# A change to a kernel

A Trainium2 kernel in Tile for eight cores. Each change is traced through the code before it is run; then its result is given, and at the end why.

## The inputs

From the reference program:

~~~python
D_MODEL = 1024
BATCH = 1
SEQ = 2048
DEPTH = 1
HEAD_DIM = 64
N_HEADS_A = 8
N_KV_A = 2
N_HEADS_B = 8
D_A = N_HEADS_A * HEAD_DIM
D_KV_A = N_KV_A * HEAD_DIM
D_B = N_HEADS_B * HEAD_DIM
D_MIX = D_A + D_B
D_IN = D_A + 2 * D_KV_A + 3 * D_B
D_FF = 4 * D_MODEL
D_PLE = 256
GRID_W = 64
ROPE_THETA = 10000.0
ROPE_HALF = HEAD_DIM // 2
Q_BLOCK = 128
DILATED_PATTERNS = ((128, 1), (512, 4), (2048, 16))
N_BUCKETS = 32
MAX_DISTANCE = 1024
EPS = 1e-6
NEG_BIG = -1e30
kernel_name = "hymba_axial_gqa_dilated_swa_encoder_layer"
_drawn_inputs = setup_float32
def setup_float32(seed: int = 0) -> dict:
    key = jax.random.key(0)
    ks = jax.random.split(key, 20)
    nrm = lambda k, shape, scale: jax.random.normal(k, shape, jnp.float32) * scale
    gain = lambda k, shape: 1.0 + 0.05 * jax.random.normal(k, shape, jnp.float32)
    return {
        "x": nrm(ks[0], (BATCH, SEQ, D_MODEL), 1.0),
        "p": nrm(ks[1], (DEPTH, BATCH, SEQ, D_PLE), 1.0),
        "w_in": nrm(ks[2], (DEPTH, D_MODEL, D_IN), D_MODEL ** -0.5),
        "g_attn_pre": gain(ks[3], (DEPTH, D_MODEL)),
        "g_q": gain(ks[4], (DEPTH, HEAD_DIM)),
        "g_k": gain(ks[5], (DEPTH, HEAD_DIM)),
        "g_out_a": gain(ks[6], (DEPTH, D_A)),
        "g_out_b": gain(ks[7], (DEPTH, D_B)),
        "w_out": nrm(ks[8], (DEPTH, D_MIX, D_MODEL), D_MIX ** -0.5),
        "g_attn_post": gain(ks[9], (DEPTH, D_MODEL)),
        "rel_bias": nrm(ks[10], (N_BUCKETS, N_HEADS_B), 0.5),
        "g_mlp_pre": gain(ks[11], (DEPTH, D_MODEL)),
        "w_ff1": nrm(ks[12], (DEPTH, D_MODEL, D_FF), D_MODEL ** -0.5),
        "w_ff2": nrm(ks[13], (DEPTH, D_FF, D_MODEL), D_FF ** -0.5),
        "g_mlp_post": gain(ks[14], (DEPTH, D_MODEL)),
        "g_ple": gain(ks[15], (DEPTH, D_MODEL)),
        "w_ple_gate": nrm(ks[16], (DEPTH, D_MODEL, D_MODEL), D_MODEL ** -0.5),
        "w_ple_proj": nrm(ks[17], (DEPTH, D_PLE, D_MODEL), D_PLE ** -0.5),
    }
def setup_float32(seed=0):
    import zlib
    import numpy as np
    out = dict(_drawn_inputs(seed))
    spreads = {}
    factors = {'g_ple': 23.875}
    for name, (base, spread) in spreads.items():
        noise = np.random.default_rng([zlib.crc32(name.encode()), seed]).standard_normal(out[name].shape)
        drawn = base * np.exp(spread * noise) if base else spread * noise
        out[name] = __import__('jax').numpy.asarray(drawn.astype(out[name].dtype))
    for name, factor in factors.items():
        out[name] = (out[name] * factor).astype(out[name].dtype)
    return out
def setup_inputs():
    return {k: jnp.asarray(v).astype(jnp.bfloat16) for k, v in setup_float32(0).items()}
~~~

## The kernel

This version passes the check below. Parts that the changes do not touch are left out, as marked.

~~~python
import contextlib
import math
import ml_dtypes
import numpy as np
import concourse.bass as bass
from concourse import mybir
from concourse.libnrt import PhysicalAddress
from concourse.replica_groups import get_dma_mask_from_physical, logical_to_physical_core_id
BF = mybir.dt.bfloat16
F32 = mybir.dt.float32
ACT = mybir.ActivationFunctionType
ALU = mybir.AluOpType
AX = mybir.AxisListType
GROUPS = [list(range(8))]
EPS = 1e-6
def input_shard_spec():
    own = ("core_a", "core_b", "hbm")
    return {"x": (None, own, None), "p": (None, None, own, None)}
def _bucket(rel):
    rel = np.asarray(rel)
    n = np.abs(rel)
    f = np.float32
    large = 8 + (
        np.log(np.maximum(n, 8).astype(f) / f(8)) / f(math.log(1024 / 8)) * f(8)
    ).astype(np.int32)
    large = np.minimum(large, 15)
    return np.where(rel > 0, 16, 0) + np.where(n < 8, n, large)
def _bias_select():
    sel = np.zeros((32, 1024), np.float32)
    def put(col, d, w):
        if w:
            sel[_bucket(d), col] = w
    for i in range(383):
        d = 191 - i
# ... lines 35 to 38 left out
    for i in range(255):
        d = 127 - i
        if 16 < abs(d) <= 64:
            put(768 + i, 16 * d, 1)
    return sel
def _all_distances():
    d = np.arange(4096) - 2047
    return (_bucket(d)[None, :] == np.arange(32)[:, None]).astype(np.float32)
def _multiplicity():
    d = np.arange(3968)[None, :] - 1920 - np.arange(128)[:, None]
    n = np.abs(d)
    return ((n <= 64) * 1.0 + (n <= 256) * (d % 4 == 0) + (n <= 1024) * (d % 16 == 0)).astype(np.float32)
def _rope():
    t = np.arange(2048)
    inv = (10000.0 ** (-np.arange(16, dtype=np.float32) / 16)).astype(np.float32)
    ang = np.concatenate(
        [(t // 64)[:, None] * inv, (t % 64)[:, None] * inv], axis=-1
    ).astype(np.float32)
    tab = 8 * np.concatenate([np.cos(ang), np.sin(ang)], -1)
    tab = tab.reshape(16, 128, 64).transpose(1, 0, 2).reshape(128, 1024)
    return np.ascontiguousarray(tab).astype(ml_dtypes.bfloat16)
def kernel(tc, ins, outs):
    nc = tc.nc
    out = outs[0]
    x = ins["x"]
    dve, act, gps, pe, sp = nc.vector, nc.scalar, nc.gpsimd, nc.tensor, nc.sync
    c_ident = nc.inline_tensor(np.eye(128).astype(ml_dtypes.bfloat16), name="c_ident")
    c_sel = nc.inline_tensor(_bias_select().astype(ml_dtypes.bfloat16), name="c_sel")
# ... lines 67 to 70 left out
    T2 = range(2)
    with contextlib.ExitStack() as es:
        es.enter_context(tc.manual_schedule())
        const = es.enter_context(tc.tile_pool(name="const", bufs=1))
        ps = es.enter_context(tc.psum_pool(name="ps", bufs=1))
        dram = es.enter_context(tc.tile_pool(name="dram", bufs=1, space=bass.MemoryType.DRAM))
        small = es.enter_context(tc.tile_pool(name="small", bufs=4))
        ffw = es.enter_context(tc.tile_pool(name="ffw", bufs=1))
        def bank(tag, shape, dtype=F32):
            return ps.tile(shape, dtype, tag=tag, name=tag, bufs=1)
        def unit(shape, dtype=F32):
            return ps.tile(shape, dtype, tag="u", name="u", bufs=2)
        def w16(name):
            return ffw.tile([128, 8, 1024], BF, tag="w16", name=name, bufs=5)
        es_att = contextlib.ExitStack()
        att = es_att.enter_context(tc.tile_pool(name="att", bufs=1, side="right"))
        es_proj = contextlib.ExitStack()
        early = es_proj.enter_context(tc.tile_pool(name="early", bufs=1))
        work = es_proj.enter_context(tc.tile_pool(name="work", bufs=2))
        w_in = ins["w_in"][0].rearrange("(k p) c -> p k c", p=128)
        xo = const.tile([128, 2, 1024], BF, name="xo")
        for t in T2:
            sp.dma_start(out=xo[:, t, :], in_=x[0, 128 * t : 128 * t + 128, :])
        w_kv = early.tile([128, 8, 256], BF, name="w_kv")
        sp.dma_start(out=w_kv[:], in_=w_in[:, :, 512:768])
        gcol = const.tile([128, 3, 8], BF, name="gcol")
        act.dma_start(out=gcol[:, 2], in_=ins["g_attn_pre"][0].rearrange("(k p) -> p k", p=128))
        ident = const.tile([128, 128], BF, name="ident")
        act.dma_start(out=ident[:], in_=c_ident[:, :])
        pid = sp.partition_id()
        gqk = early.tile([128, 2, 64], BF, name="gqk")
        act.dma_start(out=gqk[:, 0], in_=ins["g_q"][0].partition_broadcast(128))
        act.dma_start(out=gqk[:, 1], in_=ins["g_k"][0].partition_broadcast(128))
        rown = early.tile([128, 2, 64], BF, name="rown")
        sp.dma_start(out=rown[:].rearrange("p t c -> p (t c)"), in_=c_rope[:, bass.ds(pid * 128, 128)])
        w_sb = early.tile([128, 8, 256], BF, name="w_sb")
        cols = [pid * 64, pid * 64 + 1792, pid * 64 + 768, pid * 64 + 1280]
        for j in T2:
            sp.dma_start(out=w_sb[:, :, j * 64 : j * 64 + 64], in_=w_in[:, :, bass.ds(cols[j], 64)])
        rope = early.tile([128, 16, 64], BF, name="rope")
        idle = early.tile([128, 512], BF, name="idle")
        dve.memset(idle[:], 0.0)
        def warm(n, cols):
            o = bank("b", [128, 512])
            for _ in range(n):
                pe.matmul(o[:, 0:cols], lhsT=idle[:, 0:128], rhs=idle[:, 0:cols], start=True, stop=True)
        warm(10, 512)
        eps1 = const.tile([128, 2], F32, name="eps1")
        dve.memset(eps1[:, 0:1], EPS)
        dve.memset(eps1[:, 1:2], 64 * EPS)
        mhalf = const.tile([128, 1], F32, name="mhalf")
        dve.memset(mhalf[:], -0.5)
        def rsqrt(dst, src, bias):
            act.activation(out=dst, in_=src, func=ACT.Ln, bias=bias)
            act.activation(out=dst, in_=dst, func=ACT.Exp, scale=-0.5)
        kv_all = att.tile([128, 8, 260], BF, name="kv_all")
        kbz = att.tile([128, 2048], BF, name="kbz")
        qkb = att.tile([128, 2048], BF, name="qkb")
        vb = att.tile([128, 16, 66], BF, name="vb")
        dve.memset(kbz[64:128, :], 0.0)
        dve.memset(vb[:, :, 64:66], 1.0)
        gpre = const.tile([128, 8], F32, name="gpre")
        dve.tensor_copy(out=gpre[:], in_=gcol[:, 2])
        def rope_tables(eng, t1, t2, src, which, n):
            g = gqk[:, which : which + 1, :]
            for h in T2:
                eng.tensor_mul(
                    out=t1[:, :, 32 * h : 32 * h + 32], in0=src[:, :, 0:32],
                    in1=g[:, :, 32 * h : 32 * h + 32].to_broadcast([128, n, 32]),
                )
            eng.tensor_mul(
                out=t2[:, :, 0:32], in0=src[:, :, 32:64], in1=gneg[:, which : which + 1, :].to_broadcast([128, n, 32])
            )
            eng.tensor_mul(out=t2[:, :, 32:64], in0=src[:, :, 32:64], in1=g[:, :, 0:32].to_broadcast([128, n, 32]))
        def norm_rope(v, t1, t2, shape, tag):
            sq = work.tile([128, *shape, 64], BF, name="sq" + tag)
            dve.tensor_mul(out=sq[:], in0=v, in1=v)
            s2 = small.tile([128, *shape], F32, name="s2" + tag)
# ... lines 149 to 151 left out
            a = work.tile([128, *shape, 64], BF, name="ra" + tag)
            b = work.tile([128, *shape, 64], BF, name="rb" + tag)
            e = (slice(None),) * (1 + len(shape))
            lo, hi = (*e, slice(0, 32)), (*e, slice(32, 64))
            dve.tensor_mul(out=a[:], in0=v, in1=t1)
            dve.tensor_mul(out=b[lo], in0=v[hi], in1=t2[lo])
            dve.tensor_mul(out=b[hi], in0=v[lo], in1=t2[hi])
            dve.tensor_add(out=a[:], in0=a[:], in1=b[:])
            dve.tensor_mul(out=v, in0=a[:], in1=s2[:].unsqueeze(len(shape) + 1).to_broadcast([128, *shape, 64]))
        xT_own = [[early.tile([128, 4, 128], BF, name=f"xT_own{t}{e}") for e in T2] for t in T2]
        xT_all = [[early.tile([128, 8, 4, 128], BF, name=f"xT_all{t}{e}") for e in T2] for t in T2]
        kv_own = early.tile([128, 8, 260], BF, name="kv_own")
        v_own = kv_own[:, :, 128:260].rearrange("p s (t c) -> p s t c", t=2)
        dve.memset(v_own[:, :, :, 64:66], 1.0)
        qds = [early.tile([128, 4, 192], BF, name=f"qd{i}") for i in T2]
        for qd in qds:
            gps.memset(qd[:], 0.0)
        kv = bank("a", [128, 2, 256])
        cc = es_proj.enter_context(
            tc.collective(
# ... lines 172 to 174 left out
        def gather_x(t, e):
            dst = xT_all[t][e][:].rearrange("p r k c -> p r (k c)")
            sem = cc.sems[2 * t + e]
            inc = cc.remote_dma_broadcast_einops(
                dst, xT_own[t][e][:].rearrange("p k c -> p (k c)"), remote_sem=sem, repeat="R p f -> S p R f"
            )
            cc.wait_inc(sem, inc, acquire=[dst])
        xn, tps = [], []
        for t in T2:
            xn.append(work.tile([128, 1024], BF, name="xn"))
            ss = small.tile([128, 1], F32, name="ss")
            act.activation(out=xn[t][:], in_=xo[:, t, :], func=ACT.Square, scale=1 / 32, accum_out=ss[:])
            rsqrt(ss[:], ss[:], eps1[:, 0:1])
            dve.tensor_scalar_mul(xn[t][:], xo[:, t, :], ss[:])
            tps.append([unit([128, 4, 128], BF) if t else bank("cd"[e], [128, 4, 128], BF) for e in T2])
            for k in range(8):
                pe.transpose(tps[t][k // 4][:, k % 4, :], xn[t][:, k * 128 : k * 128 + 128], ident[:])
            warm(3, 512)
            dve.tensor_tensor(
                out=xT_own[t][0][:], in0=tps[t][0][:], in1=gpre[:, 0:4].unsqueeze(2).to_broadcast([128, 4, 128]),
                op=ALU.mult,
            )
# ... lines 197 to 201 left out
            else:
                dve.tensor_tensor(
                    out=xT_own[t][1][:], in0=tps[t][1][:],
                    in1=gpre[:, 4:8].unsqueeze(2).to_broadcast([128, 4, 128]), op=ALU.mult,
                )
                gather_x(0, 0)
                gather_x(0, 1)
        sc_a = const.tile([128, 1], F32, name="sc_a")
        gmax = small.tile([128, 2], F32, name="gmax")
        dve.tensor_reduce(out=gmax[:], in_=gqk[:], axis=AX.X, op=ALU.max, apply_absolute_value=True)
        dve.tensor_mul(out=sc_a[:], in0=gmax[:, 0:1], in1=gmax[:, 1:2])
        dve.tensor_scalar(out=sc_a[:], in0=sc_a[:], scalar1=70 / 8, scalar2=0.125, op0=ALU.is_le, op1=ALU.mult)
        gneg = early.tile([128, 2, 32], BF, name="gneg")
        dve.tensor_scalar_mul(gneg[:], gqk[:, :, 32:64], -1.0)
        tk = early.tile([128, 2, 2, 64], BF, name="tk")
        rope_tables(dve, tk[:, 0], tk[:, 1], rown[:], 1, 2)
        t1q = early.tile([128, 16, 64], BF, name="t1q")
        t2q = early.tile([128, 16, 64], BF, name="t2q")
# ... lines 220 to 224 left out
        passed = dram.tile([1, 2], BF, name="passed")
        sp.dma_start(out=passed[:], in_=xT_own[0][1][0:1, 0, 0:2])
        sp.dma_start(out=rope[:].rearrange("p t c -> p (t c)"), in_=c_rope[:, :])
        for j in (2, 3):
            sp.dma_start(out=w_sb[:, :, j * 64 : j * 64 + 64], in_=w_in[:, :, bass.ds(cols[j], 64)])
        rb = early.tile([32, 1], BF, name="rb")
        sp.dma_start(out=rb[:], in_=ins["rel_bias"][:, bass.ds(pid, 1)])
        sel = early.tile([32, 1024], BF, name="sel")
        sp.dma_start(out=sel[:], in_=c_sel[:, :])
        warm(8, 512)
        kvs = work.tile([128, 2, 2, 64], BF, name="kvs", bufs=1)
# ... lines 236 to 238 left out
        norm_rope(
            kvs[:], tk[:, 0].unsqueeze(1).to_broadcast([128, 2, 2, 64]),
            tk[:, 1].unsqueeze(1).to_broadcast([128, 2, 2, 64]), [2, 2], "k",
        )
        for h in T2:
            act.copy(
                out=v_own[:, 4 * h : 4 * h + 4, :, 0:64],
                in_=kv[:, :, 128 + 64 * h : 192 + 64 * h].unsqueeze(1).to_broadcast([128, 4, 2, 64]),
            )
        for hh in T2:
            tkk = bank("bc"[hh], [128, 128], BF)
            pe.transpose(tkk[:], kvs[:, hh].rearrange("p t c -> p (t c)"), ident[:])
            (act.copy if hh else dve.tensor_copy)(
                out=kv_own[:, 4 * hh : 4 * hh + 4, 0:128], in_=tkk[:].unsqueeze(1).to_broadcast([128, 4, 128])
            )
        inc = cc.remote_dma_broadcast_einops(
# ... lines 255 to 260 left out
        ys = [const.tile([128, 8, 128], BF, name=f"ys{t}") for t in T2]
        yr = [const.tile([128, 8, 128], BF, name=f"yr{t}") for t in T2]
        vdram = dram.tile([2048, 66], BF, name="vdram")
        vdv = vdram[:].rearrange("(r t p) c -> t p r c", t=2, p=128)
        def project(g, tags):
            t, r0 = g // 2, 4 * (g % 2)
            xt = xT_all[t]
            tiles = slice(2 * r0 + t, 2 * r0 + t + 7, 2)
            st = {}
            def natural(k):
                if k == 0:
                    st["pq"] = bank(tags[0], [128, 4, 128])
                for j in range(4):
                    pe.matmul(
                        st["pq"][:, j, :], lhsT=xt[k // 4][:, r0 + j, k % 4, :], rhs=w_sb[:, k, 0:128],
                        start=k == 0 and j == 0, stop=False, skip_group_check=True,
                    )
                if k == 7:
                    q = qds[g % 2][:, :, 64:128]
                    dve.tensor_copy(out=q, in_=st["pq"][:, :, 0:64])
                    act.copy(out=vb[:, tiles, 0:64], in_=st["pq"][:, :, 64:128])
                    sp.dma_start(out=vdv[t][:, r0 : r0 + 4, :], in_=vb[:, tiles, :])
                    norm_rope(q, t1q[:, tiles], t2q[:, tiles], [4], "q")
            def transposed_proj(k):
                if k == 0:
                    st["pb"] = bank("a", [128, 4, 128])
                pe.matmul(
                    st["pb"][:].rearrange("p r c -> p (r c)"), lhsT=w_sb[:, k, 128:256],
                    rhs=xt[k // 4][:, r0 : r0 + 4, k % 4, :], start=k == 0, stop=k == 7,
                )
                if k == 7:
                    cols = qkb[:].rearrange("p (r t c) -> t p r c", r=8, t=2)[t][:, r0 : r0 + 4, :]
                    dve.tensor_copy(out=cols, in_=st["pb"][:])
                    dve.tensor_mul(out=sqb[:, 4 * g : 4 * g + 4], in0=cols, in1=cols)
                    sp.dma_start(
                        out=kbz[0:64, :].rearrange("p (r t c) -> t p r c", r=8, t=2)[t][:, r0 : r0 + 4, :],
                        in_=cols[64:128],
                    )
            def queries():
                tq = bank(tags[1], [128, 2, 4, 128], BF)
                for z in T2:
                    for j in range(4):
                        pe.transpose(tq[:, z, j, :], qds[g % 2][:, j, 64 - 64 * z : 192 - 64 * z], ident[:])
                qas[g] = att.tile([128, 2, 4, 128], BF, name="qa", bufs=4)
                dve.tensor_copy(out=qas[g][:], in_=tq[:])
            return (
                [lambda k=k: natural(k) for k in range(8)], [lambda k=k: transposed_proj(k) for k in range(8)], [queries]
            )
        LAG = 2
        pipe = []
        def step(scores, weights, *fill):
            scores()
            pipe.append(weights)
            if len(pipe) > LAG:
                pipe.pop(0)()
            for f in fill:
                f()
        def drain(*fill):
            pipe.pop(0)()
            for f in fill:
                f()
        def mixer_a(g):
            t, r0 = g // 2, 4 * (g % 2)
            st = {}
            def scores(kp):
                s = unit([128, 2, 512])
                for e in T2:
                    pe.matmul(
                        s[:, e, :], lhsT=kv_all[:, kp, 0:128],
                        rhs=qas[g][:, e].rearrange("p a c -> p (a c)"), start=True, stop=True,
                    )
                st[kp] = att.tile([128, 2, 512], BF, name="pt", bufs=3)
                act.activation(out=st[kp][:], in_=s[:], func=ACT.Exp, scale=sc_a[:, 0:1])
            def weights(kp):
                if kp == 0:
                    st["o"] = bank("cd"[g % 2], [128, 4, 66])
                oa = st["o"]
                for e in T2:
                    j = 2 * kp + e
                    for i in range(4):
                        pe.matmul(
                            oa[:, i, 0:65], lhsT=st[kp][:, e, 128 * i : 128 * i + 128], rhs=kv_all[:, kp, 128 + 66 * e : 193 + 66 * e],
                            start=j == 0 and i == 0, stop=False, skip_group_check=True,
                        )
                if kp == 7:
                    rd = small.tile([128, 4], F32, name="rda")
                    dve.reciprocal(out=rd[:], in_=oa[:, :, 64])
                    y = ys[t][:, r0 : r0 + 4, 0:64]
                    if t:
                        dve.tensor_scalar_mul(rd[:], rd[:], safe[:, 0:1])
                    dve.tensor_mul(out=y, in0=oa[:, :, 0:64], in1=rd[:].unsqueeze(2).to_broadcast([128, 4, 64]))
                    if t:
                        dve.tensor_add(out=y, in0=y, in1=ya_safe[:, r0 : r0 + 4])
            return [((lambda k=k: scores(k)), (lambda k=k: weights(k))) for k in range(8)]
        half = early.tile([128, 2], BF, name="half")
        gps.memset(half[:], 0.0)
        gps.memset(half[0:64, 0:1], 1.0)
        gps.memset(half[64:128, 1:2], 1.0)
        sqb = w_kv[:].rearrange("p k (a c) -> p (k a) c", a=2)
        sc_b = const.tile([128, 1], F32, name="sc_b")
        safe = const.tile([128, 1], F32, name="safe")
        unsafe = const.tile([1, 1], mybir.dt.int32, name="unsafe")
        n2max = small.tile([128, 2], BF, name="n2max")
        lim = small.tile([128, 2], F32, name="lim")
        def norms_b():
            n2 = bank("b", [128, 16, 2])
            for j in range(16):
                pe.matmul(n2[:, j, :], lhsT=sqb[:, j, :], rhs=half[:], start=True, stop=True)
            dve.tensor_reduce(out=n2max[:], in_=n2[:].rearrange("p j s -> p s j"), axis=AX.X, op=ALU.max)
        def bound_b():
            m = bank("b", [128, 3, 128])
            for i in T2:
                pe.matmul(
                    m[:, i, :], lhsT=n2max[:, i : i + 1].to_broadcast([128, 128]), rhs=ident[:], start=True, stop=True
                )
            pe.matmul(
                m[:, 2, 0:32], lhsT=rb[:].to_broadcast([32, 128]), rhs=ident[0:32, 0:32], start=True, stop=True
            )
            bmax = small.tile([128, 1], F32, name="bmax")
            dve.tensor_reduce(out=lim[:], in_=m[:, 0:2, :], axis=AX.X, op=ALU.max)
            dve.tensor_reduce(
                out=bmax[:], in_=m[:, 2, 0:32], axis=AX.X, op=ALU.max, apply_absolute_value=True
            )
            dve.tensor_mul(out=sc_b[:], in0=lim[:, 0:1], in1=lim[:, 1:2])
            dve.tensor_scalar(
                out=sc_b[:], in0=sc_b[:], scalar1=float((8 * 50) ** 2), scalar2=0.125, op0=ALU.is_le, op1=ALU.mult
            )
            dve.scalar_tensor_tensor(sc_b[:], bmax[:], 20.0, sc_b[:], ALU.is_le, ALU.mult)
            dve.tensor_scalar(out=safe[:], in0=sc_a[:], scalar1=sc_b[:, 0:1], scalar2=64.0, op0=ALU.mult, op1=ALU.mult)
            dve.tensor_scalar(
                out=unsafe[:], in0=safe[0:1, :], scalar1=-1.0, scalar2=1.0, op0=ALU.mult, op1=ALU.add
            )
        qas = [None] * 4
        p0, p1, p2, p3 = project(0, "bc"), project(1, "dd"), project(2, "bd"), project(3, "bb")
        for f in p0[0] + p0[1] + p1[0] + p0[2]:
            f()
        eb = early.tile([32, 1], BF, name="eb")
        dve.tensor_scalar_min(eb[:], rb[:], 20.0)
        act.activation(out=eb[:], in_=eb[:], func=ACT.Exp)
        mrow = rope[:].rearrange("p a b -> p (a b)")
        mp = unit([128, 1024])
        for hh in T2:
            pe.matmul(
                mp[:, hh * 512 : hh * 512 + 512], lhsT=eb[:].to_broadcast([32, 128]), rhs=sel[:, hh * 512 : hh * 512 + 512],
                start=True, stop=True,
            )
        dve.tensor_copy(out=mrow, in_=mp[:])
        mdram = dram.tile([128, 1024], BF, name="mdram")
        bdram = dram.tile([128, 4096], BF, name="bdram")
        sp.dma_start(out=mdram[:], in_=mrow)
        m1 = att.tile([128, 4, 256], BF, name="m1")
        m2 = att.tile([128, 4, 256], BF, name="m2")
        m3 = att.tile([128, 128], BF, name="m3")
        md = mdram[:]
        sp.dma_start(out=m1[:], in_=bass.AP(md.tensor, md.offset + 127, [[1023, 128], [0, 4], [1, 256]]))
        sp.dma_start(out=m2[:], in_=bass.AP(md.tensor, md.offset + 384 + 127, [[1023, 128], [0, 4], [1, 256]]))
        sp.dma_start(out=m3[:], in_=bass.AP(md.tensor, md.offset + 768 + 127, [[1023, 128], [1, 128]]))
        w_out = w16("w_out")
        wo = ins["w_out"][0]
        sp.dma_start(out=w_out[0:64], in_=wo[0:512, :].rearrange("(h p) d -> p h d", p=64))
        sp.dma_start(out=w_out[64:128], in_=wo[512:1024, :].rearrange("(h p) d -> p h d", p=64))
        f1 = ins["w_ff1"][0].rearrange("(k p) f -> p k f", p=128)
        w_ff1 = []
        def load_ff1(c):
            w_ff1.append(w16("w_ff1"))
            for e in T2:
                sp.dma_start(
                    out=w_ff1[c][:, 4 * e : 4 * e + 4, :], in_=f1[:, 4 * e : 4 * e + 4, c * 1024 : c * 1024 + 1024]
                )
        fill = p1[1] + p1[2] + p2[0] + p2[1] + p2[2] + p3[0] + p3[1] + p3[2] + [norms_b, bound_b]
        a0, a1 = mixer_a(0), mixer_a(1)
        for n, u in enumerate(a0 + a1[:4]):
            step(*u, *fill[4 * n : 4 * n + 4])
        es_proj.close()
        es_b = contextlib.ExitStack()
        attb = es_b.enter_context(tc.tile_pool(name="attb", bufs=1, side="right"))
        v2 = attb.tile([128, 4, 4, 66], BF, name="v2")
        v3 = attb.tile([128, 16, 66], BF, name="v3")
        vv = vdram[:].rearrange("(j p r) c -> r p j c", p=128, r=4)
        for rr in range(4):
            sp.dma_start(out=v2[:, rr], in_=vv[rr])
        sp.dma_start(out=v3[:], in_=vdram[:].rearrange("(p r) c -> p r c", r=16))
        go = const.tile([128, 8], BF, name="go")
        sp.dma_start(out=go[0:64], in_=ins["g_out_a"][0].rearrange("(h p) -> p h", p=64))
        sp.dma_start(out=go[64:128], in_=ins["g_out_b"][0].rearrange("(h p) -> p h", p=64))
        sp.dma_start(out=gcol[:, 0], in_=ins["g_mlp_pre"][0].rearrange("(k p) -> p k", p=128))
        sp.dma_start(out=gcol[:, 1], in_=ins["g_ple"][0].rearrange("(k p) -> p k", p=128))
        grow = const.tile([128, 2, 1024], BF, name="grow")
        sp.dma_start(out=grow[:, 0], in_=ins["g_attn_post"][0].partition_broadcast(128))
        sp.dma_start(out=grow[:, 1], in_=ins["g_mlp_post"][0].partition_broadcast(128))
        for c in range(3):
            load_ff1(c)
        for u in a1[4:]:
            step(*u)
        ob = []
        started = [False] * 4
        def pv(v, pt, lo, n, step):
            if not ob:
                ob.extend(bank(t, [65, 512]) for t in "abcd")
            c0 = 0
            while c0 < n:
                t0 = lo + c0 * step
                b = t0 // 512
                m = min(n - c0, -(-((b + 1) * 512 - t0) // step))
                o = t0 - 512 * b
                pe.matmul(
                    ob[b][:, o : o + (m - 1) * step + 1 : step], lhsT=v, rhs=pt[:, c0 : c0 + m],
                    start=not started[b], stop=False, skip_group_check=True,
                )
                started[b] = True
                c0 += m
        def band(k_of, q_of, v_of, n_of, m, step_):
            lim = [n_of(j) for j in range(4)]
            st = {}
            def scores():
                s = unit([128, 4, 256])
                pt = st["pt"] = att.tile([128, 4, 256], BF, name="pt", bufs=3)
                for j, (a0, a1) in enumerate(lim):
                    q0 = q_of(j) + step_ * a0
                    pe.matmul(
                        s[:, j, a0:a1], lhsT=kbz[:, k_of(j) : k_of(j) + 127 * step_ + 1 : step_],
                        rhs=qkb[:, q0 : q0 + step_ * (a1 - a0 - 1) + 1 : step_], start=True, stop=True,
                    )
                f = slice(lim[0][0], 768 + lim[3][1])
                sf, pf, mf = (z[:].rearrange("p a b -> p (a b)") for z in (s, pt, m))
                act.activation(out=pf[:, f], in_=sf[:, f], func=ACT.Exp, scale=sc_b[:, 0:1])
                dve.tensor_mul(out=pf[:, f], in0=pf[:, f], in1=mf[:, f])
            def weights():
                for j, (a0, a1) in enumerate(lim):
                    pv(v_of(j), st["pt"][:, j, a0:a1], q_of(j) + step_ * a0, a1 - a0, step_)
            return scores, weights
        def comb(u):
            st = {}
            def scores():
                s = unit([128, 8, 128])
                pt = st["pt"] = att.tile([128, 8, 128], BF, name="pt", bufs=3)
                for jj in range(8):
                    rr = 8 * u + jj
                    pe.matmul(
                        s[:, jj, :], lhsT=kbz[:, rr : rr + 2033 : 16], rhs=qkb[:, rr : rr + 2033 : 16],
                        start=True, stop=True,
                    )
                act.activation(out=pt[:], in_=s[:], func=ACT.Exp, scale=sc_b[:, 0:1])
                dve.tensor_mul(out=pt[:], in0=pt[:], in1=m3[:].unsqueeze(1).to_broadcast([128, 8, 128]))
            def weights():
                for jj in range(8):
                    rr = 8 * u + jj
                    pv(v3[:, rr, 0:65], st["pt"][:, jj, :], rr, 128, 16)
            return scores, weights
        units_b = [
            band(
                lambda j, u=u: 512 * u + 128 * j, lambda j, u=u: 512 * u + 128 * j - 64,
                lambda j, u=u: vb[:, 4 * u + j, 0:65],
                lambda j, u=u: (64 if 4 * u + j == 0 else 0, 192 if 4 * u + j == 15 else 256), m1, 1,
            )
            for u in range(4)
        ]
        units_b += [
            band(
                lambda j, r=r: r + 512 * j, lambda j, r=r: r + 512 * j - 256, lambda j, r=r: v2[:, r, j, 0:65],
                lambda j: (64 if j == 0 else 0, 192 if j == 3 else 256), m2, 4,
            )
            for r in range(4)
# ... lines 524 to 527 left out
        obs = attb.tile([65, 2048], BF, name="obs")
        def finish_b1():
            for b in (2, 0, 1, 3):
                dve.tensor_copy(out=obs[:, 512 * b : 512 * b + 512], in_=ob[b][:])
        def finish_b2(hh):
            tb = bank("ab"[hh], [128, 4, 2, 66], BF)
            for i in range(8):
                c0 = 1024 * hh + 128 * i
                pe.transpose(tb[:, i // 2, i % 2, 0:65], obs[:, c0 : c0 + 128], ident[0:65, 0:65])
            rd = small.tile([128, 4, 2], F32, name="rd")
            dve.reciprocal(out=rd[:], in_=tb[:, :, :, 64])
            for t in T2:
                dve.tensor_mul(
                    out=ys[t][:, 4 * hh : 4 * hh + 4, 64:128], in0=tb[:, :, t, 0:64],
                    in1=rd[:, :, t : t + 1].to_broadcast([128, 4, 64]),
                )
        late = es.enter_context(tc.tile_pool(name="late", bufs=1, reuse_waits="tile"))
        work = es.enter_context(tc.tile_pool(name="work2", bufs=2, reuse_waits="tile"))
        def mean_sq(src, n, dst, on_dve=False):
            junk = work.tile([128, 1024], BF, name="junk", bufs=1)
            j = junk[:, 0 : int(np.prod(src.shape[1:]))]
            if len(src.shape) == 3:
                j = j.rearrange("p (a b) -> p a b", a=src.shape[1])
            if on_dve:
                dve.scalar_tensor_tensor(j, src, 1 / n, src, ALU.mult, ALU.mult, accum_out=dst)
            else:
                act.activation(out=j, in_=src, func=ACT.Square, scale=n**-0.5, accum_out=dst)
        def transposed(dst, src, tag, g, e):
            tp = bank(tag, [128, 4, 128], BF)
            for k in range(4):
                pe.transpose(tp[:, k, :], src[:, 512 * e + 128 * k : 512 * e + 128 * k + 128], ident[:])
            dve.tensor_tensor(
                out=dst[:], in0=tp[:], in1=g[:, 4 * e : 4 * e + 4].unsqueeze(2).to_broadcast([128, 4, 128]),
                op=ALU.mult,
            )
        def mm512(o, lhsT, w, ks, n, c):
            for k in ks:
                pe.matmul(
                    o, lhsT=lhsT(k), rhs=w(k)[:, 512 * c : 512 * c + 512], start=k == 0, stop=k == n - 1
                )
        def residual_stats(st, o, c, g):
            if c == 0:
                st["v"] = small.tile([128, 2], F32, name="v")
                st["og"] = work.tile([128, 1024], F32, name="og")
            mean_sq(o[:], 1024, st["v"][:, c : c + 1])
            dve.tensor_mul(
                out=st["og"][:, 512 * c : 512 * c + 512], in0=o[:], in1=grow[:, g, 512 * c : 512 * c + 512]
            )
        def residual_sum(st, g, bias, res, dst):
            v = st["v"]
            dve.scalar_tensor_tensor(v[:, 0:1], v[:, 0:1], bias, v[:, 1:2], ALU.add, ALU.add)
            gps.tensor_tensor(out=v[:, 0:1], in0=v[:, 0:1], in1=mhalf[:], op=ALU.pow)
            c0, c1 = slice(0, 512), slice(512, 1024)
            dve.scalar_tensor_tensor(dst[:, c0], st["og"][:, c0], v[:, 0:1], res[:, c0], ALU.mult, ALU.add)
            scaled = work.tile([128, 512], BF, name="scaled", bufs=1)
            act.activation(out=scaled[:], in_=st["og"][:, c1], func=ACT.Copy, scale=v[:, 0:1])
            dve.tensor_add(out=dst[:, c1], in0=scaled[:], in1=res[:, c1])
        h1 = [late.tile([128, 1024], BF, name=f"h1{t}") for t in T2]
        h2 = [late.tile([128, 1024], BF, name=f"h2{t}") for t in T2]
        x2 = [[late.tile([128, 4, 128], BF, name=f"x2{t}{e}") for e in T2] for t in T2]
        x3 = [[late.tile([128, 4, 128], BF, name=f"x3{t}{e}") for e in T2] for t in T2]
        fT = [late.tile([128, 32, 128], BF, name=f"fT{t}") for t in T2]
        e1 = [late.tile([128, 1], F32, name=f"e1{t}") for t in T2]
        ppj = late.tile([128, 2, 1024], BF, name="ppj")
        def post_attention(t, tags):
            st = {}
            def norms():
                v = small.tile([128, 2], F32, name="vy")
                for a in T2:
                    mean_sq(yr[t][:, :, 64 * a : 64 * a + 64], 512, v[:, a : a + 1], t == 0)
                dve.tensor_scalar_add(v[:], v[:], EPS)
                gps.tensor_tensor(out=v[:], in0=v[:], in1=mhalf[:].to_broadcast([128, 2]), op=ALU.pow)
                st["yn"] = work.tile([128, 8, 128], BF, name="yn")
                for a in T2:
                    dve.tensor_scalar_mul(
                        st["yn"][:, :, 64 * a : 64 * a + 64], yr[t][:, :, 64 * a : 64 * a + 64], v[:, a : a + 1]
                    )
            def turn(e):
                st[f"yT{e}"] = work.tile([128, 4, 128], BF, name="yT", bufs=4)
                transposed(st[f"yT{e}"], st["yn"][:].rearrange("p a b -> p (a b)"), tags[e], go, e)
            def out_proj(c, ks):
                if ks[0] == 0:
                    st[c] = bank(tags[1 - c], [128, 512])
                mm512(st[c][:], lambda k: st[f"yT{k // 4}"][:, k % 4, :], lambda k: w_out[:, k, :], ks, 8, c)
                if ks[-1] == 7:
                    residual_stats(st, st[c], c, 0)
            def add():
                residual_sum(st, 0, EPS, xo[:, t, :], h1[t])
            def turn2():
                for e in T2:
                    transposed(x2[t][e], h1[t], tags[e], gcol[:, 0], e)
            def eps2():
                mean_sq(h1[t][:], 1024, e1[t][:], True)
                dve.tensor_scalar_add(e1[t][:], e1[t][:], EPS)
                dve.tensor_mul(out=e1[t][:], in0=e1[t][:], in1=e1[t][:])
                dve.tensor_scalar_mul(e1[t][:], e1[t][:], EPS)
            return norms, turn, out_proj, add, turn2, eps2
        def ff1(t, tags):
            def piece(f):
                pf = bank(tags[(f // 4) % len(tags)], [128, 4, 128])
                for e in range(4):
                    c0 = 128 * ((f + e) % 8)
                    for k in range(8):
                        pe.matmul(
                            pf[:, e, :], lhsT=w_ff1[f // 8][:, k, c0 : c0 + 128], rhs=x2[t][k // 4][:, k % 4, :],
                            start=k == 0, stop=k == 7,
                        )
                rl = work.tile([128, 4, 128], BF, name="rl")
                act.activation(out=rl[:], in_=pf[:], func=ACT.Relu)
                dve.tensor_mul(out=fT[t][:, f : f + 4, :], in0=rl[:], in1=rl[:])
            return [lambda f=f: piece(f) for f in range(0, 32, 4)]
        poT = const.tile([128, 2, 2, 128], BF, name="poT")
        def p_turn():
            tpp = bank("c", [128, 2, 2, 128], BF)
            for t in T2:
                for k in T2:
                    pe.transpose(tpp[:, t, k, :], po[:, t, 128 * k : 128 * k + 128], ident[:])
            dve.tensor_copy(out=poT[:], in_=tpp[:])
        def p_projection(t):
            pq = unit([128, 2, 512])
            for c in T2:
                mm512(pq[:, c], lambda k: poT[:, t, k, :], lambda k: w_ple[:, k, :], T2, 2, c)
            act.activation(out=ppj[:, t, :], in_=pq[:].rearrange("p a b -> p (a b)"), func=ACT.Copy, scale=0.5)
        def ff2(o, t, c, ks):
            for k in ks:
                pe.matmul(
                    o[:], lhsT=fT[t][:, k, :], rhs=w_ff2[k // 8][:, k % 8, 512 * c : 512 * c + 512],
                    start=k == 0, stop=k == 31,
                )
        es_cc = contextlib.ExitStack()
        cc = es_cc.enter_context(tc.collective(replica_groups=GROUPS, shared_outs=[y[:] for y in yr], sems=2))
        passed2 = dram.tile([1, 2], BF, name="passed2")
        w_ple = late.tile([128, 2, 1024], BF, name="w_ple")
        po = const.tile([128, 2, 256], BF, name="po")
        def swap(t):
            inc = cc.remote_dma_broadcast_einops(
                yr[t][:], ys[t][:], remote_sem=cc.sems[t], rearrange="R p S f -> S p R f"
            )
            cc.wait_inc(cc.sems[t], inc, acquire=[yr[t][:]])
            if t == 0:
                sp.dma_start(out=passed2[:], in_=yr[0][0:1, 0, 0:2])
                sp.dma_start(out=w_ple[:], in_=ins["w_ple_proj"][0].rearrange("(k p) d -> p k d", p=128))
                sp.dma_start(out=po[:], in_=ins["p"][0, 0].rearrange("(t p) d -> p t d", p=128))
                load_ff1(3)
        ya_safe = const.tile([128, 8, 64], BF, name="ya_safe")
        dve.memset(ya_safe[:], 0.0)
        unsafe_r = []
        def read_flag():
            unsafe_r.append(nc.values_load(unsafe[0:1, 0:1], min_val=0, max_val=1))
        def by_true_max():
# ... lines 678 to 680 left out
            far = x3[0][0][:].rearrange("p a b -> p (a b)")[:, 0:496]
            sp.dma_start(out=rb_f, in_=ins["rel_bias"][:, bass.ds(pid, 1)])
            sp.dma_start(out=sel_f, in_=c_self[:, :])
            for c in range(8):
                cs = slice(512 * c, 512 * c + 512)
                o = bank("ab"[c % 2], [128, 512])
                pe.matmul(o[:], lhsT=rb_f.to_broadcast([32, 128]), rhs=sel_f[:, cs], start=True, stop=True)
                dve.tensor_copy(out=bvec[:, cs], in_=o[:])
            sp.dma_start(out=bdram[:], in_=bvec)
            bd = bdram[:]
            sp.dma_start(out=bias[:, 0:3968], in_=bass.AP(bd.tensor, bd.offset + 127, [[4095, 128], [1, 3968]]))
            sp.dma_start(out=mult, in_=c_mult[:, :])
            for c in range(8):
                cs = slice(496 * c, 496 * c + 496)
                dve.tensor_scalar(
                    out=far, in0=mult[:, cs], scalar1=0.0, scalar2=-1e30, op0=ALU.is_equal, op1=ALU.mult
                )
                dve.tensor_add(out=bias[:, cs], in0=bias[:, cs], in1=far)
            for g in range(4):
                for z, dst in enumerate((h2[g // 2], ppj[:, g // 2])):
                    dve.tensor_copy(out=dst[:, 512 * (g % 2) : 512 * (g % 2) + 512], in_=qas[g][:, z])
            def rows(q, keys, v, off, dst):
                m, rd = small.tile([128, 2], F32, name="ms"), small.tile([128, 1], F32, name="rs")
                s = []
                for h in T2:
                    s.append(unit([128, 1024]))
                    for c in T2:
                        pe.matmul(
                            s[h][:, 512 * c : 512 * c + 512], lhsT=q(h), rhs=keys(h, c), start=True, stop=True
                        )
                    if off is not None:
                        dve.scalar_tensor_tensor(
                            s[h][:], s[h][:], 0.125, bias[:, bass.ds(off + 1024 * h, 1024)], ALU.mult, ALU.add
                        )
                    dve.tensor_reduce(out=m[:, h : h + 1], in_=s[h][:], axis=AX.X, op=ALU.max)
                scale = 0.125 if off is None else 1.0
                dve.tensor_max(out=m[:, 0:1], in0=m[:, 0:1], in1=m[:, 1:2])
                dve.tensor_scalar_mul(m[:, 0:1], m[:, 0:1], -scale)
                o = bank("b", [128, 66])
                for h in T2:
                    p = h1[h][:]
                    act.activation(out=p, in_=s[h][:], func=ACT.Exp, scale=scale, bias=m[:, 0:1])
                    if off is not None:
                        dve.tensor_mul(out=p, in0=p, in1=mult[:, bass.ds(off + 1024 * h, 1024)])
                    tp = bank("a", [128, 8, 128], BF)
                    for j in range(8):
                        pe.transpose(tp[:, j, :], p[:, 128 * j : 128 * j + 128], ident[:])
# ... lines 728 to 734 left out
                dve.reciprocal(out=rd[:], in_=o[:, 64:65])
                dve.tensor_scalar_mul(dst, o[:, 0:64], rd[:, 0:1])
            with tc.For_i(0, 8, 1) as r:
                one = bass.ds(r, 1)
                for t in T2:
                    rows(
                        lambda h: qkb[:, bass.ds(r * 256 + 128 * t, 128)],
                        lambda h, c: kbz[:, 1024 * h + 512 * c : 1024 * h + 512 * c + 512],
                        lambda h, j: vb[:, 8 * h + j, 0:65], 1920 - 128 * t - r * 256,
                        ys[t][:, one, 64:128].rearrange("p a c -> p (a c)"),
                    )
                    rows(
                        lambda h: (ppj[:, t] if h else h2[t])[:, bass.ds(r * 128, 128)],
                        lambda h, c: kv_all[:, 4 * c : 4 * c + 4, 0:128],
                        lambda h, j: kv_all[:, j, 128 + 66 * h : 193 + 66 * h], None,
                        (ya_safe[:, one] if t else ys[t][:, one, 0:64]).rearrange("p a c -> p (a c)"),
                    )
        def guard():
            with tc.If(unsafe_r[0] != 0):
                by_true_max()
        post0, post1 = post_attention(0, "ab"), post_attention(1, "cd")
        fills = {
            0: [read_flag], 1: [finish_b1],
            4: [lambda: finish_b2(0), lambda: finish_b2(1), guard, lambda: swap(0)],
            7: [post0[0]], 11: [lambda: post0[1](0), lambda: post0[1](1)],
            12: [lambda: post0[2](0, range(4))], 13: [lambda: post0[2](0, range(4, 8)), p_turn],
            14: [lambda: post0[2](1, range(4))], 15: [lambda: post0[2](1, range(4, 8))],
        }
        for n, u in enumerate(mixer_a(2) + mixer_a(3)):
# ... lines 764 to 768 left out
        p_projection(1)
        spin = bank("d", [128, 512])
        for _ in range(6):
            pe.matmul(spin[:], lhsT=ident[:], rhs=w_ple[:, 0, 0:512], start=True, stop=True)
        post0[3]()
        post0[4]()
# ... lines 775 to 777 left out
        arrived = dram.tile([1, 2], BF, name="arrived")
        sp.dma_start(out=arrived[:], in_=yr[1][0:1, 0, 0:2])
        late2 = es.enter_context(tc.tile_pool(name="late2", bufs=1, side="right", reuse_waits="tile"))
        f2 = ins["w_ff2"][0].rearrange("(k p) d -> p k d", p=128)
        w_ff2 = []
        for c in range(4):
            w_ff2.append(late2.tile([128, 8, 1024], BF, name=f"w_ff2{c}") if c < 2 else w16("w_ff2"))
# ... lines 785 to 789 left out
        sp.dma_start(out=w_gate[:], in_=ins["w_ple_gate"][0].rearrange("(k p) d -> p k d", p=128))
# ... lines 791 to 814 left out
        gple = const.tile([128, 8], F32, name="gple")
        dve.tensor_copy(out=gple[:], in_=gcol[:, 1])
        fin = h1
        rows = out[0].rearrange("(r t p) d -> t p r d", r=8, t=2)
        def send(t, cs, sem):
            inc = cc.remote_dma_broadcast_einops(
                every[t][:, :, cs], fin[t][:, cs], remote_sem=sem, repeat="R p f -> S p R f"
            )
            cc.wait_inc(sem, inc, acquire=[every[t][:, :, cs]])
        def tail(t):
            st = {}
            def turn(e, first=None):
                tp = unit([128, 4, 128], BF)
                for k in range(4):
                    pe.transpose(tp[:, k, :], h2[t][:, 512 * e + 128 * k : 512 * e + 128 * k + 128], ident[:])
                if first is not None:
                    first()
                dve.tensor_copy(out=x3[t][e][:], in_=tp[:])
            def squares():
                st["v"] = small.tile([128, 2], F32, name="v3")
                for e in T2:
                    mean_sq(h2[t][:, 512 * e : 512 * e + 512], 256, st["v"][:, e : e + 1])
            def scale():
                v = st["v"]
                dve.scalar_tensor_tensor(v[:, 0:1], v[:, 0:1], 4 * EPS, v[:, 1:2], ALU.add, ALU.add)
                gps.tensor_tensor(out=v[:, 0:1], in0=v[:, 0:1], in1=mhalf[:], op=ALU.pow)
                dve.tensor_add(out=h2[t][:], in0=h2[t][:], in1=ppj[:, t, :])
            def gate(c0, w, tag):
                cs = slice(c0, c0 + w)
                o = bank(tag, [128, w])
                for k in range(8):
                    pe.matmul(
                        o[:], lhsT=x3[t][k // 4][:, k % 4, :], rhs=w_gate[:, k, cs], start=k == 0, stop=k == 7
                    )
                th = work.tile([128, w], BF, name="th")
                act.activation(out=th[:], in_=o[:], func=ACT.Tanh, scale=st["v"][:, 0:1])
                def finish():
                    gp = work.tile([128, w], BF, name="gp")
                    dve.tensor_mul(out=gp[:], in0=th[:], in1=ppj[:, t, cs])
                    dve.tensor_add(out=fin[t][:, cs], in0=gp[:], in1=h2[t][:, cs])
                return finish
            return turn, squares, scale, gate
# ... lines 857 to 859 left out
        for c in T2:
            o = bank("ab"[c], [128, 512])
            ff2(o, 0, c, range(32))
            residual_stats(st0, o, c, 1)
        residual_sum(st0, 1, e1[0][:], h1[0], h2[0])
        turn, squares, scale, gate = tail(0)
        o = bank("c", [128, 512])
        ff2(o, 1, 0, range(0, 14))
        turn(0)
# ... lines 869 to 872 left out
        gate(0, 512, "a")()
        send(0, slice(0, 512), cc.sems[0])
        sp.dma_start(out=rows[0][:, :, 0:512], in_=every[0][:, :, 0:512])
        ff2(o, 1, 0, range(22, 32))
        residual_stats(st1, o, 0, 1)
        gate(512, 256, "b")()
        send(0, slice(512, 768), cc.sems[1])
        sp.dma_start(out=rows[0][:, :, 512:768], in_=every[0][:, :, 512:768])
        o = bank("d", [128, 512])
        ff2(o, 1, 1, range(32))
        residual_stats(st1, o, 1, 1)
        residual_sum(st1, 1, e1[1][:], h1[1], h2[1])
        last = gate(768, 256, "a")
        spin = unit([128, 512])
        for _ in range(5):
            pe.matmul(spin[:], lhsT=ident[:], rhs=ppj[:, 0, 0:512], start=True, stop=True)
        def to_first(pieces):
            for arm in tc.SwitchCoreId([mybir.EngineType.Pool]):
# ... lines 891 to 894 left out
                for t, c0, w, sem in pieces:
                    cs = slice(c0, c0 + w)
                    if rank:
                        cc.remote_dma(
                            every[t][:, rank, cs], fin[t][:, cs], remote_sem=cc.sems[sem], pid=to.pnc,
                            routing_id=to.rid, dma_engine_mask=masks[rank],
                        )
                    else:
                        cc.wait_inc(
                            cc.sems[sem], sum(m.bit_count() for m in masks[1:]), acquire=[every[t][:, 1:8, cs]]
                        )
        turn, squares, scale, gate = tail(1)
# ... lines 907 to 914 left out
        with tc.If(pid == 0):
            for t, c0 in [(0, 768), (1, 0), (1, 256), (1, 512), (1, 768)]:
                cs = slice(c0, c0 + 256)
                sp.dma_start(out=rows[t][:, 0, cs], in_=fin[t][:, cs])
                sp.dma_start(out=rows[t][:, 1:8, cs], in_=every[t][:, 1:8, cs])
~~~

## The check

Each version is built for the chip and then run in the instruction-level simulator with its race detector on. The run must end, and the outputs must be finite and agree with the reference within bounds. A version can fail by a data race, a semaphore race, a deadlock, NaN or inf, wrong values, a read of memory that it has not written, or a refusal by the build. The simulator fills memory that was never written with NaN and refuses most reads of bytes that still belong to an earlier tile. Tile gives a tile its slot at its first write; tiles of one tag take their slots in the order in which the code first writes them, while other ready work may be reordered; a deadlock over slots is found when the kernel is built. The race detector takes semaphore waits and drains, with what follows from them, as order. Queue order serves between TensorE's matmuls and transposes, except in the row-tile case below; on another engine it does not order a compute instruction's write after an earlier compute instruction's read, whatever the distance. It also counts as data races, when nothing orders them, two engines on one PSUM bank and 32-partition quadrant, reads included; two matmuls from different row tiles of one tiling mode into one bank and quadrant; and two Pool instructions in which different Q7 cores both read or both write the same 16 partitions, the cores being counted from each operand's start partition. A wait on an engine's compute instruction covers its earlier compute instructions. Most reads of SBUF or PSUM bytes last written under another tensor's name are refused, padding included.

## Change 1, to the kernel above

~~~diff
--- before.py
+++ after.py
@@ -392,29 +392,28 @@
             )
         qas = [None] * 4
         p0, p1, p2, p3 = project(0, "bc"), project(1, "dd"), project(2, "bd"), project(3, "bb")
-        for f in p0[0] + p0[1] + p1[0] + p0[2]:
-            f()
         eb = early.tile([32, 1], BF, name="eb")
         dve.tensor_scalar_min(eb[:], rb[:], 20.0)
         act.activation(out=eb[:], in_=eb[:], func=ACT.Exp)
         mrow = rope[:].rearrange("p a b -> p (a b)")
-        mp = unit([128, 1024])
-        for hh in T2:
-            pe.matmul(
-                mp[:, hh * 512 : hh * 512 + 512], lhsT=eb[:].to_broadcast([32, 128]), rhs=sel[:, hh * 512 : hh * 512 + 512],
-                start=True, stop=True,
-            )
-        dve.tensor_copy(out=mrow, in_=mp[:])
         mdram = dram.tile([128, 1024], BF, name="mdram")
         bdram = dram.tile([128, 4096], BF, name="bdram")
-        sp.dma_start(out=mdram[:], in_=mrow)
         m1 = att.tile([128, 4, 256], BF, name="m1")
         m2 = att.tile([128, 4, 256], BF, name="m2")
         m3 = att.tile([128, 128], BF, name="m3")
-        md = mdram[:]
-        sp.dma_start(out=m1[:], in_=bass.AP(md.tensor, md.offset + 127, [[1023, 128], [0, 4], [1, 256]]))
-        sp.dma_start(out=m2[:], in_=bass.AP(md.tensor, md.offset + 384 + 127, [[1023, 128], [0, 4], [1, 256]]))
-        sp.dma_start(out=m3[:], in_=bass.AP(md.tensor, md.offset + 768 + 127, [[1023, 128], [1, 128]]))
+        def factors(hh):
+            cs = slice(512 * hh, 512 * hh + 512)
+            mp = bank("d", [128, 512])
+            pe.matmul(mp[:], lhsT=eb[:].to_broadcast([32, 128]), rhs=sel[:, cs], start=True, stop=True)
+            dve.tensor_copy(out=mrow[:, cs], in_=mp[:])
+            if hh:
+                sp.dma_start(out=mdram[:], in_=mrow)
+                md = mdram[:]
+                for o, dst in ((0, m1), (384, m2)):
+                    sp.dma_start(out=dst[:], in_=bass.AP(md.tensor, md.offset + o + 127, [[1023, 128], [0, 4], [1, 256]]))
+                sp.dma_start(out=m3[:], in_=bass.AP(md.tensor, md.offset + 768 + 127, [[1023, 128], [1, 128]]))
+        for f in p0[0] + p0[1] + p1[0][:6] + p0[2] + p1[0][6:]:
+            f()
         w_out = w16("w_out")
         wo = ins["w_out"][0]
         sp.dma_start(out=w_out[0:64], in_=wo[0:512, :].rearrange("(h p) d -> p h d", p=64))
@@ -427,7 +426,8 @@
                 sp.dma_start(
                     out=w_ff1[c][:, 4 * e : 4 * e + 4, :], in_=f1[:, 4 * e : 4 * e + 4, c * 1024 : c * 1024 + 1024]
                 )
-        fill = p1[1] + p1[2] + p2[0] + p2[1] + p2[2] + p3[0] + p3[1] + p3[2] + [norms_b, bound_b]
+        fill = p1[1] + p1[2] + [lambda: factors(0), lambda: factors(1)] + p2[1] + p2[0]
+        fill += p3[1] + p3[0] + p2[2] + [norms_b, bound_b] + p3[2]
         a0, a1 = mixer_a(0), mixer_a(1)
         for n, u in enumerate(a0 + a1[:4]):
             step(*u, *fill[4 * n : 4 * n + 4])
~~~

### Trace

1. The diff, hunk by hunk.
 - Hunk 1a: the early run of `p0[0] + p0[1] + p1[0] + p0[2]` moves below and becomes `p0[0] + p0[1] + p1[0][:6] + p0[2] + p1[0][6:]`. Banks b, a, d, c.
 - Hunk 1b: `mp = unit([128, 1024])` (tag u, two banks) is replaced by `factors(hh)`, each call taking `bank("d", [128, 512])`. The DMAs to `mdram`, `m1`, `m2`, `m3` move into `factors(1)`.
 - Hunk 2: `fill` gains two factors entries and is reordered: p2[1] before p2[0], p3[1] before p3[0], p2[2] moved behind p3[0], p3[2] put last. Banks a, b, d.

2. Early run. `project(1,"dd")` allocates `pq` in d at k 0 and holds it through k 7. Between k 5 and k 6 stands `p0[2]`, whose `tq` is `bank(tags[1], ...)` with tags "bc", so bank c. Does that collide with the open group in d? No: c is a different bank, and `st["pq"]` of p1 keeps d. `p0[2]` reads `qds[0][:, j, ...]`, which p0[0] at k 7 has filled and `norm_rope` has rewritten; the zero columns come from `gps.memset(qd[:], 0.0)`. This move closes.

3. Data of `factors`. Who writes what it reads? `eb` is written by `tensor_scalar_min` and the Exp above it; `sel` by its DMA; `ident` is not needed. Each matmul is K 32, M 128, N 512 fp32, which is one 2 KiB bank. hh = 0 writes `mrow[:, 0:512]`, hh = 1 writes `mrow[:, 512:1024]`, and only then does `mdram[:]` receive the whole row. The three reads of `mdram` follow under the same name with the old offsets: 127, 384+127, 768+127. The loop `for o, dst in ((0, m1), (384, m2))` matches the removed lines. `mrow` aliases `rope`, whose last printed use is as input to the q tables; the exact table lines are left out, but the old code also wrote `mrow` after them and Tile tracks the tile. Operands are legal: VectorE reads PSUM and writes bf16 to SBUF.

4. The length of the fill. 8 (p1[1]) + 1 (p1[2]) + 2 (factors) + 8 (p2[1]) + 8 (p2[0]) + 8 (p3[1]) + 8 (p3[0]) + 1 (p2[2]) + 2 (norms_b, bound_b) + 1 (p3[2]) = 47. The loop `enumerate(a0 + a1[:4])` gives n = 0..11, four entries each, 48 places. Nothing is dropped. Indices: p1[1] 0-7, p1[2] 8, factors 9 and 10, p2[1] 11-18, p2[0] 19-26, p3[1] 27-34, p3[0] 35-42, p2[2] 43, norms_b 44, bound_b 45, p3[2] 46.

5. When do the mixers take their banks? In `step`, scores run, the weights are appended, and `if len(pipe) > LAG` pops one, before the fills. With LAG 2, step 0 and step 1 pop nothing, step 2 pops unit 0, step n pops unit n-2. Unit 0 is a0 with kp 0 and takes `bank("cd"[0])`, bank c, at step 2. Unit 7 is popped at step 9 and ends a0's use of c. Unit 8 is a1 with kp 0, popped at step 10, and takes `bank("cd"[1])`, bank d. Unit 15, a1 with kp 7, is popped at step 17 of the whole sequence, that is after `es_proj.close()` and after the remaining `for u in a1[4:]` steps (12 to 15), by a later step. So `oa` owns bank d from step 10 on.

6. Bank d against the fills. Step 2 runs fills 8-11: p1[2]'s `tq` in d, then factors(0) and factors(1) in d. Each is read out by a VectorE copy before the next takes the slot, and nothing else holds d. That part closes. Step 10 runs fills 40-43 after the pop: p3[0] with k 5, 6, 7, and then index 43, p2[2]. `p2 = project(2, "bd")`, so its `queries` runs `tq = bank(tags[1], ...)` with tags[1] = "d". At that place d already belongs to a1's `oa`, which has only its kp 0 matmuls.

7. Can `tq` get the slot? Tag d has `bufs=1`. The first write of `tq`, `pe.transpose(tq[:, z, j, :], ...)`, comes after the first write of `oa`, so it needs `oa` to be released. The release of `oa` depends on all its accessors, among them the matmuls of kp 1 to 7, and the `reciprocal` and `tensor_mul` at kp 7. Those matmuls are on TensorE, first at step 11 (`weights(1)`) and last at step 17, all issued behind the transposes. The kernel is under `es.enter_context(tc.manual_schedule())`, and the whole fill/step interleave is a hand-written order. In that order TensorE stands at the transposes waiting for a release that only its own later matmuls bring. That is a cycle.

8. The same point in the version before. There p2[2] stood at index 8 + 1 + 8 + 8 = 25, step 6, four steps before `oa` took d, so d was free. Without the two factors entries the new place would be 41, step 10 too, so the reorder itself, and not the two added entries, crosses the boundary. Could another order of ready work save it? Only if the transposes were let behind steps 11 to 17 on TensorE: `qas[2]` is not wanted before `mixer_a(2)`, so the data would allow it. A manual schedule gives no printed sign of such freedom.

9. Remaining fills. p2[1] and p3[1] use a, each read out by the copy to `qkb` at k 7. p2[0], p3[0], norms_b, bound_b, p3[2] take b one after another, each read out before the next. p2[0] rewrites `qds[0]` after p0[2] has read it; p3[0] rewrites `qds[1]` after p1[2] at index 8. p2[2] at 43 reads `qds[0]`, which only p2[0] wrote last. `norms_b` reads all 16 rows of `sqb`: groups 0 to 3 are written by p0[1], p1[1], p2[1], p3[1], all earlier. `sc_b` is ready before `band`. No value fault appears.

10. Weighing. The values, shapes and the new `factors` accesses hold. The one fault is the bank d order: p2[2] asks for d at step 10 while a1's accumulator holds it until step 17 on the same engine. It is met on every run of the written order, before any numbers come out, and a deadlock over slots is found when the kernel is built. The forecast is a deadlock; what is left for a pass is a scheduler that moves the transposes back.

Verdict before the run: it deadlocks (chance of passing: 8 in 100).

### Result

The version deadlocked.

~~~text
concourse.bass_interp.DeadlockException: Deadlock detected!
Tile d_749 (needed by I-750, InstMatmult from kernel.py::303) is waiting for a slot of tag 'd' (without tag= or offset=, a tile's tag is its name) of pool 'ps' (bufs=1); all of that tag's slots are held by d_712.
If the tiles on a line above must be live at the same time, raise bufs= for their tag or give some of them another tag.
Core 0, ins I-751, InstMatmult from kernel.py::303 deadlocked waiting for instruction I-750, InstMatmult from kernel.py::303 to start in instruction I-751
Core 0, ins I-752, InstMatmult from kernel.py::303 deadlocked waiting for instruction I-750, InstMatmult from kernel.py::303 to start in instruction I-752
Core 0, ins I-754, InstMatmult from kernel.py::303 deadlocked waiting for instruction I-751, InstMatmult from kernels/tile_own_c
~~~

## Trying a fix

Steps 5 to 7 found it. `d_712` is `oa`, taken by a1's first weights at step 10; `d_749` is p2[2]'s `tq`, and `I-750` its first transpose. The message is cut in its last line. Tags "bb" give `tq` free bank b and keep the new order.

~~~diff
--- before.py
+++ after.py
@@ -392,5 +392,5 @@
             )
         qas = [None] * 4
-        p0, p1, p2, p3 = project(0, "bc"), project(1, "dd"), project(2, "bd"), project(3, "bb")
+        p0, p1, p2, p3 = project(0, "bc"), project(1, "dd"), project(2, "bb"), project(3, "bb")
         eb = early.tile([32, 1], BF, name="eb")
         dve.tensor_scalar_min(eb[:], rb[:], 20.0)
~~~

At fill 43 bank b's last tile is p3[0]'s `pq`, whose final matmuls and two copies stand at fill 42. `norms_b` at 44 waits only for the copy into `qas[2]`, so every wait on b points backwards. Bank d keeps p1[2], the two `factors` tiles, then a1's `oa`. Shapes and space totals stay the same. What remains is a second fault in the reordered fills that the build stop hid; the recount finds none. Chance of passing: 91 in 100.

The patched version passed the check.

The run confirms that `tq` fits bank b and that the new `fill` order gives right values; the patched version was not run on a chip. The patch cures the fault and keeps the whole change. Its price is one more wait: `norms_b` takes b only after the copy of p2's transposes out of it. By the same count, moving `p2[2]` right behind `p2[0]` (27, step 6) should also serve; that was not run. "waits only for the copy into `qas[2]`" holds for bank b alone: `norms_b` also waits for `sqb`.

## Why change 1 failed

The rule, from the code and the message: a tag with `bufs=1` has one slot, which goes to the tile written first and is held until that tile's last use. A later tile of the tag can never start where its first write stands, in an engine's order, before instructions that the holder still needs; here that engine is TensorE.

In the starting kernel `p2[2]` stood at 8 + 1 + 8 + 8 = 25, step 6, four steps before the accumulator took d; nothing else kept the two apart.

On a chip. The build stops while the instructions are being ordered, so no program exists and nothing reaches a chip.

The trace in hindsight. The forecast was right, by the right cause. Steps 4, 5 and 6 give the deciding count and hold: 47 entries against 48 places, and `p2[2]` at 43 in step 10, behind kp 0 of `mixer_a(1)`. Step 7 completes the cycle.

Step 5's "popped at step 17" counts on steps after the `a1[4:]` loop, and the loop that runs those is not printed; the cycle needs only that kp 1 comes at step 11. Step 3 errs in one detail: it calls the input to the q tables the last printed use of `rope`, but no such use is printed, and the last one printed before `mrow` is the DMA that fills `rope`. The verdict does not depend on it. Step 8 left open whether the scheduler could move the transposes; the deadlock answers that it does not. Step 9's finding of no value fault is supported by the patched version, which passes with the same `fill`.

To carry over. When a list of fill work is reordered between pipelined steps over single-slot PSUM tags, recompute each entry's step and compare it with the step at which a long accumulation first writes the same tag, pipeline lag included.
